# A change to a kernel

A Trainium2 kernel in raw Bass. Each change is traced through the code before it is run; then its result is given, and at the end why.

## The inputs

From the reference program:

~~~python
D_MODEL = 2048
BATCH = 1
SEQ = 128
DEPTH = 4
DEC_BATCH = 1
DEC_SEQ = 256
PAST_LEN = 128
GRID_W = 64
N_MIXERS = 3
N_A = (DEPTH + 2) // 3
N_B = (DEPTH + 1) // 3
N_C = DEPTH // 3
NORM_EPS = 1e-6
MLA_HEADS = 16
QK_NOPE = 128
QK_ROPE = 64
V_HEAD = 128
KV_LORA = 512
MLA_WIDTH = MLA_HEADS * V_HEAD
MLA_NQ = MLA_HEADS * (QK_NOPE + QK_ROPE)
MLA_IN = MLA_NQ + KV_LORA + QK_ROPE + MLA_WIDTH
ROPE_BASE = 10000.0
Q_BLOCK = 128
S5_WIDTH = D_MODEL
S5_GROUP = 16
S5_GROUPS = S5_WIDTH // S5_GROUP
S5_STATE = 64
DT_MIN = 1e-3
DT_MAX = 1e-1
GLA_HEADS = 4
GLA_DK = D_MODEL // 2 // GLA_HEADS
GLA_DV = D_MODEL // GLA_HEADS
GATE_RANK = 16
GATE_NORM = 16.0
GLA_CHUNK = 64
GLA_NK = GLA_HEADS * GLA_DK
GLA_NV = GLA_HEADS * GLA_DV
GLA_IN = 2 * GLA_NK + 2 * GLA_NV + 2 * GATE_RANK
kernel_name = "hybrid_diffusion_mla_s5_gla_step"
~~~

## The kernel

This version passes the check below. Parts that the changes do not touch are left out, as marked.

~~~python
from contextlib import ExitStack
import numpy as np
import concourse.bass as bass
from concourse import mybir
ALU = mybir.AluOpType
ACT = mybir.ActivationFunctionType
AX = mybir.AxisListType
F32 = mybir.dt.float32
U32 = mybir.dt.uint32
F32R = mybir.dt.float32r
P = 128
D = 2048
# ... lines 13 to 20 left out
GC = 512
# ... lines 22 to 26 left out
SG, SC, SN, ST = 128, 16, 64, 8
SCH = TOK // ST
SCX = CTX // ST
GH, GDK, GDV, GRANK, GCH = 4, 256, 512, 16, 64
# ... lines 31 to 38 left out
HB, SLICE = 16, 752
# ... lines 40 to 62 left out
def layer_jobs(layers):
    jobs = []
    for l in layers:
        jobs += {
            0: [(f"q{l}", 8, 384), (f"ckv{l}", 1, GC), (f"krope{l}", 1, ROPE), (f"gate{l}", 4, GC), (f"ukv{l}", 2, GC),
                (f"out{l}", 4, GC)],
            1: [(f"{name}{l}", 4, GC) for name in ("u", "gate", "glu", "out")],
            2: [(f"glr{l}", 1, 2 * GRANK)] + [(f"{name}{l}", n, GC) for name, n in GLA_ORDER] + [(f"out{l}", 4, GC)],
        }[l % 3]
    return jobs
def banks_used(name):
    if name[:3] in ("ckv", "out") or name[0] == "v" or (name[0] == "q" and name[1:].isdigit()):
# ... lines 75 to 80 left out
def ada_after(layers):
    at, n = {}, ADA_START
    for l in layers:
        if l + 1 < DEPTH:
            hosts = {0: [("q", 8), ("ckv", 1), ("gate", 4), ("out", 3)], 1: [("u", 4), ("gate", 4), ("glu", 4)],
# ... lines 86 to 109 left out
def build(nc, ins, outs, consts, layers=range(DEPTH)):
    ctx = ExitStack()
    with ctx:
# ... lines 113 to 116 left out
        raw = sb("raw", [P, 4, 4, GC])
        with nc.sbuf_tensor("w_hi", [P, 2, 4, GC], F32R) as w_hi, nc.sbuf_tensor("w_lo", [P, 2, 4, GC], F32R) as w_lo:
            pass
        mrow = sb("mrow", [P, 8 * 2 * GC])
# ... lines 121 to 133 left out
        ADA_AFTER = ada_after(layers)
# ... lines 135 to 156 left out
        ada_used = sem("ada_used")
# ... lines 158 to 176 left out
        class Stages:
            def __init__(self, eng):
                self.eng, self.n = eng, 0
            def at(self, name):
                assert stage_names[self.n] == name, (stage_names[self.n], name)
                self.eng.drain().then_inc(stage_done, 1)
                self.n += 1
                self.eng.wait_ge(stage_done, 3 * self.n)
# ... lines 185 to 188 left out
        def chunk_landed(eng, name, g, s):
            r = RING[name, g, s]
            eng.wait_ge(landed[r % 4], 16 * (r // 4 + 1))
        def chunk_summed(eng, n):
            name, g, s = dense[n]
            if s == 3 and banks_used(name):
                eng.wait_ge(sums_ready, SUMS[name, g] + banks_used(name))
            else:
                eng.wait_ge(chunk_used, sum(k[2] < 3 or not banks_used(k[0]) for k in dense[:n + 1]))
        def raw_of(name, g, s):
            return raw[:, RING[name, g, s] % 4, :, :]
        def load_chunk(sp, name, g, s, src, cols):
            r = RING[name, g, s]
            if r >= 4:
                before, n, q = ring[r - 4]
                if before == "ada":
                    sp.wait_ge(ada_used, 4 * n + q + 1)
                else:
                    sp.wait_ge(lo_ready, chunk(before, n, q) + 1)
            nc.sync.dma_start(raw_of(name, g, s)[:, :, 0:cols], src).then_inc(landed[r % 4], 16)
        def load_ada(sp, a, s):
            wv = w["ada_w"][a // ADA_LAYER].rearrange("(s k p) n -> s p k n", k=4, p=P)
            col = (a % ADA_LAYER) * GC
            load_chunk(sp, "ada", a, s, wv[s, :, :, col:col + GC], GC)
        def load_part(sp, name, g, s, src, cols):
            load_chunk(sp, name, g, s, src, cols)
            if (name, g) in ADA_AFTER:
                load_ada(sp, ADA_AFTER[name, g], s)
        def load_job(sp, name, groups, weight, col0, cols=GC):
            load_parts(sp, name, weight, col0, cols, 0, 4 * groups)
        def load_parts(sp, name, weight, col0, cols, first, end):
            wv = weight.rearrange("(s k p) n -> s p k n", k=4, p=P)
# ... lines 221 to 227 stand in the diff
                for m in range(banks_used(name)):
                    if s == 0 and taken_before(name, g, m):
                        pe.wait_ge(bank_taken[m], taken_before(name, g, m))
                    if s == 0 and bank_wait:
                        bank_wait(m)
                    for k in range(4):
                        kt = 4 * s + k
                        first, last = kt == 0, kt == KT - 1
                        if tiles is not None:
                            width = tiles[m]
                            at = sum(tiles[:m])
                            for n, (wp, hp) in enumerate(((w_hi, hT_hi), (w_hi, hT_lo), (w_lo, hT_hi))):
                                mm = nc.tensor.matmul(banks[m][0:width, 0:TOK], wp[:, slot, k, at:at + width],
                                                      hp[:, kt, :], start=(first and n == 0), stop=(last and n == 2))
                        else:
                            for n, (hp, wp) in enumerate(((hT_hi, w_hi), (hT_hi, w_lo), (hT_lo, w_hi))):
                                mm = nc.tensor.matmul(banks[m][:, 0:cols], hp[:, kt, m * P:(m + 1) * P],
                                                      wp[:, slot, k, 0:cols],
                                                      start=(first and n == 0), stop=(last and n == 2))
                    if s == 3:
# ... lines 248 to 253 stand in the diff
                    between(s)
        def pe_ada_part(pe, a, s):
            if s == 0 and a and a - 1 not in ADA_TURNED_APART:
                pe_ada_turn(pe, a - 1)
            chunk_landed(pe, "ada", a, s)
            for k in range(4):
                at = 2 * (4 * s + k)
                mm = nc.tensor.matmul(banks[4][32 * k:32 * k + 32, :], silu_pad[:, at:at + 32], raw_of("ada", a, s)[:, k, :],
                                      start=(s == 0), stop=(s == 3), skip_group_check=True)
            mm.then_inc(ada_used, 1)
        def pe_ada(pe, a):
            for s in range(4):
                pe_ada_part(pe, a, s)
        def pe_ada_turn(pe, a):
            pe.wait_ge(ada_copied, a + 1)
            if a - 1 in ADA_READ:
                pe.wait_ge(ada_turned, a + ada_reads(a))
            for j in range(4):
                at = 8 * (a % ADA_LAYER) + 2 * j
                nc.tensor.matmul(banks[5][:, at:at + 2], ada_rows(a)[:, j * P:(j + 1) * P], ada_pick, start=True, stop=True)
            nc.tensor.drain().then_inc(ada_turned, 1)
        def ada_reads(a):
            return sum(r < a for r in ADA_READ)
        def ada_rows(a):
            at = [place for end, place in ((8, 6144), (21, 22240), (24, 12800), (32, 12288), (36, 19200), (48, 12928)) if a < end]
            return view(at[0], GC)
        def act_ada(a):
            nc.scalar.wait_ge(ada_used, 4 * (a + 1))
            if a == ADA_START:
                nc.scalar.wait_ge(x_saved, 16)
            act_copy(ada_rows(a), banks[4][:, :])
            nc.scalar.drain().then_inc(ada_copied, 1)
# ... lines 286 to 293 left out
        def split_chunk(eng, name, g, s):
            cols = [j[2] for j in jobs if j[0] == name][0]
            n = chunk(name, g, s)
            raw_ = raw_of(name, g, s)
            if cols == 384:
                parts = [(slice(0, 256), 0, NOPE), (slice(256, 384), NOPE, NOPE + ROPE)]
                src = raw_[:, :, 0:cols].rearrange("p k (h n) -> p k h n", h=2)
                pick = lambda to, out, a, b: (to[:, n % 2, :, out].rearrange("p k (h n) -> p k h n", h=2), src[:, :, :, a:b])
            elif cols == ROPE:
                parts = [(slice(d * ROPE, (d + 1) * ROPE), 0, ROPE) for d in range(2)]
                pick = lambda to, out, a, b: (to[:, n % 2, :, out], raw_[:, :, a:b])
            else:
                parts = [(slice(0, cols), 0, cols)]
                pick = lambda to, out, a, b: (to[:, n % 2, :, out], raw_[:, :, a:b])
            if eng == "act":
                chunk_landed(nc.scalar, name, g, s)
                if n >= 2:
                    chunk_summed(nc.scalar, n - 2)
                for part in parts:
                    dst, src_ = pick(w_hi, *part)
                    nc.scalar.activation(dst, src_, ACT.Copy)
                nc.scalar.drain().then_inc(hi_ready, 1)
            else:
                nc.vector.wait_ge(hi_ready, n + 1)
                for part in parts:
                    dst, src_ = pick(w_lo, *part)
                    nc.vector.tensor_tensor(dst, src_, pick(w_hi, *part)[0], ALU.subtract)
                nc.vector.drain().then_inc(lo_ready, 1)
        def split_next(eng, name, g):
# ... lines 323 to 345 stand in the diff
                act_ada(ADA_AFTER[name, groups - 1])
        def bank_ready(eng, name, g, m):
            eng.wait_ge(sums_ready, SUMS[name, g] + m + 1)
        def bank_free(eng, m):
            eng.drain().then_inc(bank_taken[m], 1)
        h_splits = {"act": 0, "dve": 0}
        def split_h(eng, quarters=range(4), h32=h32):
            for q in quarters:
                k = slice(4 * q, 4 * q + 4)
                h_splits[eng] += 1
                if eng == "act":
                    nc.scalar.activation(hT_hi[:, k, :], h32[:, k, :], ACT.Copy)
                    nc.scalar.drain().then_inc(h_hi_ready, 1)
                else:
                    nc.vector.wait_ge(h_hi_ready, h_splits[eng])
                    nc.vector.tensor_tensor(hT_lo[:, k, :], h32[:, k, :], hT_hi[:, k, :], ALU.subtract)
        def act_copy(out, in_):
            return nc.scalar.activation(out, in_, ACT.Copy)
        VEC = {"c_ctx": (0, 0), "c": (0, 16), "b_glu": (0, 32), "d": (0, 48), "norm_pre": (0, 64),
               "norm_post": (1, 0), "gla_b_g": (1, 64), "ada0": (2, 0), "ada1": (3, 0)}
        rows_v = view(6656, 4, P)
        def vec(name, at=0, n=16):
            tile_, col = VEC[name]
# ... lines 369 to 432 left out
                for k in range(8 * half, 8 * half + 8):
                    for t in range(NT):
                        nc.tensor.transpose(banks[k % 8][:, t * P:(t + 1) * P], xn[:, t, k * P:(k + 1) * P],
                                            ident[:, :])
                st.at(f"norm{l}.turned{half}")
                st.at(f"norm{l}.copied{half}")
            st.at(f"norm{l}.split")
        def pe_spread_gate(pe, l):
            pe.wait_ge(gates_ready, parked(l))
            for c in range(2):
                for k in range(KT):
                    nc.tensor.matmul(banks[c * 4 + k // 4][:, (k % 4) * P:(k % 4 + 1) * P],
                                     G_small[:, k, c:c + 1].broadcast_to([P, P]), ident[:, :],
                                     start=True, stop=True)
        def pe_out(pe, st, l):
            st.at(f"out{l}.gate_copied")
            def last_turned(s):
                if l == 0 and s == 0:
                    pe_ada_turn(pe, 23)
            for g in range(4):
                group_sums(pe, f"out{l}", g, None, between=last_turned if g == 3 else None)
            st.at(f"out{l}.projected")
            st.at(f"out{l}.stats")
# ... lines 456 to 470 stand in the diff
            if l == 0:
                pe_ada_turn(pe, 20)
            st.at(f"mix{l}.projected")
            st.at(f"mix{l}.kv_rstd")
            st.at(f"mix{l}.kv_normed")
            for kt in range(4):
                for t in range(4):
                    nc.tensor.transpose(banks[kt][:, t * P:(t + 1) * P], ckv_sb[:, t, kt * P:(kt + 1) * P], ident[:, :])
            nc.tensor.transpose(banks[4][:, TOK:KEYS], kr_sb[:, 3, :], ident[:, :])
            nc.tensor.transpose(banks[4][:, 0:ROPE], krT[0:ROPE, 0:CTX], ident[0:ROPE, 0:ROPE])
            st.at(f"mix{l}.kv_transposed")
            st.at(f"mix{l}.kv_copied")
            for j in range(9):
                src = qr[:, j, CTX:TOK] if j < 8 else krT[:, CTX:TOK]
                nc.tensor.matmul(banks[j // 2][:, (j % 2) * LAT:(j % 2 + 1) * LAT], swap_t, src, start=True, stop=True)
            st.at(f"mix{l}.rotated")
            st.at(f"mix{l}.roped")
            pe_attention(pe, st, l)
        def seen(t):
            return (0, CTX) if t == 0 else (CTX, KEYS)
        kv_ready = sem("kv_ready")
        kv_copied = sem("kv_copied")
        scores_ready = sem("scores_ready")
# ... lines 494 to 498 left out
        def split_pair(eng, l, pair):
            if pair < 8:
                split_chunk(eng, f"ukv{l}", pair // 4, pair % 4)
            else:
                split_next(eng, f"ukv{l}", 1)
        def score_bank(h, t):
            return banks[2 * (h % 2) + (t == 2)][:, 384:512] if t == 0 else banks[2 * (h % 2) + (t == 2)][:, 0:384]
        def copy_piece(eng, l, pair, j):
            unit, copy = {"act": (nc.scalar, act_copy), "dve": (nc.vector, nc.vector.tensor_copy)}[eng]
            if j % 2 != (eng == "dve"):
# ... lines 509 to 585 left out
        def act_program(act):
# ... lines 587 to 593 left out
            for a in range(ADA_START):
                act_ada(a)
# ... lines 596 to 601 left out
            split_next("act", None, 0)
# ... lines 603 to 622 left out
        def act_out(act, st, l):
# ... lines 624 to 626 left out
            def write(g):
                for t in range(NT):
                    bank_ready(nc.scalar, f"out{l}", g, t)
                    act_copy(o_sb[:, t, g * GC:(g + 1) * GC], banks[t][:, :])
                    nc.scalar.activation(sq_junk[:, t * GC:(t + 1) * GC], banks[t][:, :], ACT.Square,
                                         accum_out=ss_parts[:, t, g:g + 1])
                    bank_free(nc.scalar, t)
            stream("act", f"out{l}", write)
            st.at(f"out{l}.projected")
            st.at(f"out{l}.stats")
            nc.scalar.activation(rs, ss, ACT.Sqrt, scale=1.0 / D, bias=eps_c)
            st.at(f"out{l}.rstd")
            if l != layers[-1]:
                for t in range(NT):
                    act.wait_ge(x_added, NT * (parked(l) - 1) + t + 1)
                    nc.scalar.activation(sq_junk, x[:, t, :], ACT.Square, accum_out=ss[:, t:t + 1])
                    nc.scalar.drain()
            st.at(f"out{l}.added")
        def act_mla(act, st, l):
            def q_write(g):
                for m in range(2):
                    bank_ready(nc.scalar, f"q{l}", g, m)
                    act_copy(qn[:, 2 * g + m, :], banks[m][:, 0:TOK])
                    bank_free(nc.scalar, m)
# ... lines 651 to 657 stand in the diff
                    act.wait_ge(s5_w_stored, 16 * HB)
                    act.wait_ge(s5_k_done, HB)
                    act.wait_ge(s5_k_stored, 16 * ST * HB)
                    for n in range(2):
                        act.wait_ge(s5_ca_stored[n], 16 * HB)
                for t in range(NT):
# ... lines 664 to 670 stand in the diff
                    bank_ready(nc.scalar, f"gate{l}", g, m)
                    nc.scalar.activation(gateT[:, 4 * g + m, :], banks[m][:, 0:TOK], ACT.Silu)
                    bank_free(nc.scalar, m)
            stream("act", f"gate{l}", gate_write)
            for t in range(NT):
                nc.scalar.activation(qn_junk, ckv_sb[:, t, :], ACT.Square, accum_out=ss[:, t:t + 1])
                nc.scalar.drain()
            nc.scalar.activation(rs, ss, ACT.Sqrt, scale=1.0 / LORA, bias=eps_c)
            st.at(f"mix{l}.projected")
            st.at(f"mix{l}.kv_rstd")
            st.at(f"mix{l}.kv_normed")
            st.at(f"mix{l}.kv_transposed")
            for kt in range(4):
                act_copy(ckv_hi[:, kt, :], banks[kt][:, :])
                nc.scalar.drain().then_inc(ckv_hi_ready, 1)
            st.at(f"mix{l}.kv_copied")
            st.at(f"mix{l}.rotated")
            st.at(f"mix{l}.roped")
            base = 16 * nth(l)
            def exps(h):
                act.wait_ge(maxes_ready, base + h + 1)
                for t in range(3):
                    a, b = seen(t)
# ... lines 694 to 713 left out
        def dve_program(dve):
# ... lines 715 to 728 left out
            split_next("dve", None, 0)
# ... lines 730 to 758 left out
        def dve_out(dve, st, l):
# ... lines 760 to 765 left out
            stream("dve", f"out{l}", None, last_read)
# ... lines 767 to 780 left out
        def dve_mla(dve, st, l):
            def q_write(g):
# ... lines 783 to 785 left out
            def prepare(g, s):
                if l == 0:
                    dve_s5_prepare(dve, 4 * g + s - 1)
                    if (g, s) == (5, 1):
                        dve_ada(11, ((0, 32, 48),))
            stream("dve", f"q{l}", q_write, prepare)
            stream("dve", f"ckv{l}", None, lambda g, s: prepare(8, s))
# ... lines 793 to 797 left out
            stream("dve", f"krope{l}", krope_write)
            stream("dve", f"gate{l}")
# ... lines 800 to 930 left out
        def pe_gla(pe, st, l):
# ... lines 932 to 952 left out
            def turning(h):
                def between(s):
                    if s < 2:
                        pe_turn_o(pe, h, 2 * s)
                        pe_turn_o(pe, h, 2 * s + 1)
                return between
            group_sums(pe, f"glr{l}", 0, [2 * GRANK])
            group_sums(pe, f"qa{l}", 0, [P] * 4, between=qa_between)
            group_sums(pe, f"ka{l}", 0, [P] * 4, between=ka_between)
            for g in range(2):
                group_sums(pe, f"va{l}", g, None)
            pe_unit(pe, l, 0)
            group_sums(pe, f"r0_{l}", 0, [P] * 4, bank_wait=after_unit(0))
            pe_unit(pe, l, 1)
            group_sums(pe, f"r1_{l}", 0, [P] * 4, bank_wait=after_unit(1), between=turning(0))
            group_sums(pe, f"qb{l}", 0, [P] * 4, between=turning(1))
            group_sums(pe, f"kb{l}", 0, [P] * 4)
            for g in range(2):
                group_sums(pe, f"vb{l}", g, None)
            pe_unit(pe, l, 2)
            group_sums(pe, f"r2_{l}", 0, [P] * 4, bank_wait=after_unit(2))
            pe_unit(pe, l, 3)
            group_sums(pe, f"r3_{l}", 0, [P] * 4, bank_wait=after_unit(3), between=turning(2))
# ... lines 976 to 1052 left out
        def act_gla(act, st, l):
            def qk_write(name, which, h):
                def write(g):
# ... lines 1056 to 1061 left out
                return write
            def v_write(name):
                def write(g):
# ... lines 1065 to 1068 left out
                return write
            def r_write(h):
                def write(g):
# ... lines 1072 to 1076 left out
                return write
# ... lines 1078 to 1084 left out
            def decays(h, d):
# ... lines 1086 to 1091 left out
                late = g_kd[d][:, :, :, sh * GCH:(sh + 1) * GCH]
                nc.scalar.activation(late, late, ACT.Exp, scale=S)
# ... lines 1094 to 1096 left out
            def head_decays(h, group):
                def between(g, s):
                    if g == group and s == 2:
                        decays(h, 0)
                    if g == group and s == 3:
                        decays(h, 1)
                return between
# ... lines 1104 to 1114 left out
            stream("act", f"glr{l}")
            stream("act", f"qa{l}", qk_write("qa", 0, 0))
            stream("act", f"ka{l}", qk_write("ka", 1, 0), ka_between)
            stream("act", f"va{l}", v_write("va"), va_between)
            act_unit(act, 0)
            stream("act", f"r0_{l}", r_write(0), head_decays(1, 0))
            act_unit(act, 1)
            stream("act", f"r1_{l}", r_write(1))
            stream("act", f"qb{l}", qk_write("qb", 0, 2))
            stream("act", f"kb{l}", qk_write("kb", 1, 2))
            stream("act", f"vb{l}", v_write("vb"), head_decays(2, 1))
            act_unit(act, 2)
            stream("act", f"r2_{l}", r_write(2), head_decays(3, 0))
            act_unit(act, 3)
            stream("act", f"r3_{l}", r_write(3))
# ... lines 1130 to 1150 left out
        def dve_gla(dve, st, l):
# ... lines 1152 to 1157 left out
            def qk_write(name, which, h):
                def write(g):
# ... lines 1160 to 1165 left out
                return write
            def v_write(name):
                def write(g):
# ... lines 1169 to 1171 left out
                return write
# ... lines 1173 to 1200 left out
            def exponents(h, d):
                b, _, tiles = halves(h, d)
# ... lines 1203 to 1207 left out
                late = g_kd[d][:, :, :, sh * GCH:(sh + 1) * GCH].rearrange("p t j c -> p j t c")
                v.tensor_tensor(late, b[:, :, tiles, sh, edge:edge + 1].broadcast_to([P, 2, 2, GCH]), b[:, :, tiles, sh, :], ALU.subtract)
                v.drain().then_inc(g_cum_ready, 1)
            def decayed(h, d):
                _, k, tiles = halves(h, d)
# ... lines 1213 to 1222 left out
                v.tensor_tensor(kd[:, :, :, sh, :], kd[:, :, :, sh, :], k[:, :, tiles, sh, :], ALU.mult)
# ... lines 1224 to 1227 left out
                v.tensor_tensor(kd[:, :, :, fh, :], g_kda[d][:, :, tiles, :],
                                dn[:, :, tiles, sh:sh + 1].broadcast_to([P, 2, 2, GCH]), ALU.mult)
# ... lines 1230 to 1235 left out
            def prepare(h, s):
                if s == 2:
                    exponents(h, 0)
                if s == 3:
                    decayed(h, 0)
                    exponents(h, 1)
                if s == 4:
                    decayed(h, 1)
# ... lines 1244 to 1259 left out
            def va_between(g, s):
# ... lines 1261 to 1273 left out
                if g == 1:
                    prepare(0, s)
            stream("dve", f"glr{l}", glr_write)
            stream("dve", f"qa{l}", qk_write("qa", 0, 0), qa_between)
            stream("dve", f"ka{l}", qk_write("ka", 1, 0), ka_between)
            stream("dve", f"va{l}", v_write("va"), va_between)
            dve_unit(dve, 0)
            stream("dve", f"r0_{l}", None, lambda g, s: prepare(1, s))
            dve_unit(dve, 1)
            stream("dve", f"r1_{l}", None, lambda g, s: gate(0, s - 1) if s < 3 else None)
            stream("dve", f"qb{l}", qk_write("qb", 0, 2), lambda g, s: gate(1, s - 1) if s < 3 else None)
            stream("dve", f"kb{l}", qk_write("kb", 1, 2))
            stream("dve", f"vb{l}", v_write("vb"), lambda g, s: prepare(2, s) if g == 1 else None)
            dve_unit(dve, 2)
            stream("dve", f"r2_{l}", None, lambda g, s: prepare(3, s))
            dve_unit(dve, 3)
            stream("dve", f"r3_{l}", None, lambda g, s: gate(2, s - 1) if s < 3 else None)
# ... lines 1291 to 1369 left out
        bcp = scratch[:, 0:HB * SLICE].rearrange("p (b n) -> p b n", b=HB)
# ... lines 1371 to 1406 left out
        bc_dram = nc.dram_tensor("s5_slices_dram", (P, HB, SLICE), F32, kind="Internal").ap()
        wbt_dram = nc.dram_tensor("s5_in_dram", (16, P, 2048), F32, kind="Internal").ap()
        ca_dram = nc.dram_tensor("s5_out_dram", (HB, P, 2, 2, 4, 128), F32, kind="Internal").ap()
        k_dram = nc.dram_tensor("s5_k_dram", (HB, ST, SC, 8, 128), F32, kind="Internal").ap()
# ... lines 1411 to 1423 left out
        FILL_C, FILL_POW, FILL_B = 0, 8, 12
# ... lines 1425 to 1428 left out
        def pe_s5_fills(pe, a):
            for f in FILL_AFTER[a]:
# ... lines 1431 to 1439 left out
                if f < FILL_POW:
                    r, d, k = f // 4, f // 2 % 2, f % 2
                    for t in range(8):
                        for g2 in range(2):
                            cols = ident[:, :].rearrange("p (a h q) -> p a h q", h=2, q=SC)[:, :, g2, :]
                            mm = nc.tensor.matmul(bank[g2 * 64:(g2 + 1) * 64, t * 64:(t + 1) * 64], rowc[:, r, d, 8 * k + t, :], cols,
# ... lines 1446 to 1455 left out
        def take_b(eng, copy, f):
            eng.wait_ge(fill_ready, f + 1)
            r, q = (f - FILL_B) // 4, 4 * ((f - FILL_B) % 4)
            got = fill_bank(f)[:, :].rearrange("p (a d b g) -> p a d b g", a=4, d=2, b=HB)
# ... lines 1460 to 1483 left out
        def dve_s5_fills(dve):
            v = nc.vector
            for f in range(FILL_POW, FILL_B):
                dve.wait_ge(fill_ready, f + 1)
                r, late, bank = (f - FILL_POW) // 2, (f - FILL_POW) % 2, fill_bank(f)
                if late:
# ... lines 1490 to 1495 left out
                got = bank[:, :].rearrange("p (m d b g) -> p m d b g", m=4, d=2, b=HB)
                for d in range(2):
                    for at, n in ((POWERS_IN, 7), (POWERS_OUT, 8)):
# ... lines 1499 to 1501 left out
                        m = min(4, n - 4 * late)
                        to = to[:, 4 * late:4 * late + m] if up else to[:, ::-1][:, 4 * late:4 * late + m]
# ... lines 1504 to 1529 left out
        def dve_s5_poles(dve):
# ... lines 1531 to 1570 left out
            v.tensor_tensor(f_re, tr, a_re, ALU.mult)
            v.tensor_tensor(tp[:, 0:P], pr[:, 1, 1, :], a_im, ALU.mult)
            v.tensor_tensor(f_im, pr[:, 1, 1, :], a_re, ALU.mult)
            v.tensor_tensor(tp[:, P:2 * P], tr, a_im, ALU.mult)
            v.drain()
            v.tensor_tensor(f_re, f_re, tp[:, 0:P], ALU.add)
            v.tensor_tensor(f_im, f_im, tp[:, P:2 * P], ALU.subtract)
            v.drain()
            v.tensor_tensor(f_re, f_re, den, ALU.mult)
            v.tensor_tensor(f_im, f_im, den, ALU.mult)
            v.drain()
            for lo, n in ((1, 1), (1, 2), (1, 4)):
                by = n
                def pow_(r, k0, k):
                    return pr[:, r, k0:k0 + k, :]
                def rep_(r):
                    return pr[:, r, by:by + 1, :].broadcast_to([P, n, P])
                cmul(pow_(0, n + 1, n), pow_(1, n + 1, n), pow_(0, 1, n), pow_(1, 1, n), rep_(0), rep_(1),
                     tp[:, 0:n * P].rearrange("p (k n) -> p k n", k=n))
            v.drain().then_inc(powers_ready, 1)
            dve.wait_ge(b_rows_in, 16 * 2)
            fb = [f.unsqueeze(2).broadcast_to([P, P, SC]) for f in (f_re, f_im)]
            rb = [rowb[:, r, :].rearrange("p (n q) -> p n q", q=SC) for r in range(2)]
# ... lines 1594 to 1611 stand in the diff
            if n % 2 and n < 2 * HB:
                dve_s5_out_weights(dve, n // 2)
            elif n % 2 == 0 and n < 2 * HB:
                dve_s5_in_weights(dve, n // 2)
        def powered(out, t, hb, at, factors, n, d):
            whole = bc[hb % 2]
            f = whole[:, factors + 128 * d:factors + 128 * d + 128].rearrange("p (a q) -> p a q", q=SC)
            f = f.unsqueeze(2).broadcast_to([P, 8, n, SC])
            for r, to in enumerate((out, t)):
                first = at + 8 * n * d + 4 * n * r
                powers = whole[:, first:first + 4 * n].unsqueeze(1).unsqueeze(3).broadcast_to([P, 2, 4 * n, SC])
                nc.vector.tensor_tensor(to, powers, f, ALU.mult)
        def dve_s5_in_weights(dve, hb):
            v = nc.vector
            if hb == 0:
                dve.wait_ge(x_saved, 16)
                v.memset(bd, 0.0)
                v.memset(signs[:, 0:1], 1.0)
                v.memset(signs[:, 1:2], -1.0)
            dve.wait_ge(bc_in[hb % 2], 16 * (hb // 2 + 1))
            if hb:
                dve.wait_ge(s5_turned, 4 * hb)
            v.drain()
# ... lines 1635 to 1644 left out
                last = v.tensor_tensor(im, im, t[:, 0], ALU.add)
            last.then_inc(s5_w_ready, 1)
        def dve_s5_out_weights(dve, hb):
            v = nc.vector
            if hb >= 2:
                dve.wait_ge(s5_ca_stored[hb % 2], 16 * 2 * (hb // 2))
            v.drain()
            ca_ = [ca[hb % 2][:, d, :, :, :].rearrange("p r g (j q) -> p (r g) j q", q=SC) for d in range(2)]
            for d in range(2):
                powered(ca_[d][:, :, 1 - d:9 - d, :], s5_t[d].rearrange("p (a j q) -> p a j q", a=8, q=SC),
                        hb, POWERS_OUT, 256, 8, d)
                at = 256 + 128 * d
                v.tensor_tensor(ca[hb % 2][:, d, :, :, 128 * d:128 * d + SC],
                                bc[hb % 2][:, at:at + 128].rearrange("p (r g q) -> p r g q", r=2, g=4),
                                signs.unsqueeze(2).unsqueeze(3).broadcast_to([P, 2, 4, SC]), ALU.mult)
            v.drain()
            for d in range(2):
                t = s5_t[d].rearrange("p (r g n) -> p r g n", r=2, g=4)
                re, im = [ca[hb % 2][:, d, r, :, SC - 16 * d:144 - 16 * d] for r in range(2)]
                v.tensor_tensor(re, re, t[:, 1], ALU.subtract)
                last = v.scalar_tensor_tensor(out=im, in0=im, scalar=-1.0, in1=t[:, 0], op0=ALU.mult, op1=ALU.subtract)
            last.then_inc(s5_c_ready, 1)
        def dve_s5_kernels(dve, hb):
# ... lines 1668 to 1676 stand in the diff
                    for r in range(2):
                        at = (2 * d + r) * P
                        mm = nc.tensor.transpose(banks[6 + g % 2][:, at:at + P], wb[:, d, r, g, :], ident[:, :])
                mm.then_inc(s5_turned, 1)
        def pe_s5_kernels(pe, hb):
            pe.wait_ge(s5_c_ready, hb + 1)
            pe.wait_ge(s5_bd_ready, hb + 1)
            if hb:
                pe.wait_ge(s5_k_done, hb)
            for d, q0, c0 in ((1, 1, 0), (0, 0, 112)):
                for r in range(2):
                    for g in range(4):
                        mm = nc.tensor.matmul(banks[3][32 * g:32 * g + 32, c0:c0 + 128], bd[:, d, r, g, :],
# ... lines 1690 to 1697 stand in the diff
                act_copy(wbt[:, g, :, :, :].rearrange("p h c n -> p c h n"),
                         banks[6 + g % 2][:, :].rearrange("p (c h n) -> p c h n", c=4, h=2)).then_inc(s5_turned_copied, 1)
        def act_s5_blocks(act, hb):
            act.wait_ge(bc_in[hb % 2], 16 * (hb // 2 + 1))
            act.wait_ge(s5_w_ready, hb + 1)
            for g2 in range(2):
                rows = slice(64 * g2, 64 * g2 + 64)
                cp = act_copy(bd.rearrange("p d r g n -> p (d r g) n")[rows, :, 16 * g2:16 * g2 + 16],
                              bc[hb % 2][rows, 0:256].rearrange("p (a q) -> p a q", q=SC))
            cp.then_inc(s5_bd_ready, 1)
        def act_s5_kernels(act, hb):
            act.wait_ge(s5_k_ready, hb + 1)
            if hb:
                act.wait_ge(s5_k_stored, 16 * ST * hb)
            act_copy(kw.rearrange("p (a n) -> p a n", a=2)[:, :, 0:112], banks[3][:, 0:256].rearrange("p (a n) -> p a n", a=2)[:, :, 0:112])\
                .then_inc(s5_k_copied, 1)
        def pool_load_slice(hb):
            nc.gpsimd.dma_start(bc[hb % 2], bc_dram[:, hb, :]).then_inc(bc_in[hb % 2], 16)
        def pool_s5_slices(pool):
            for eng in ("act", "dve"):
                pool.wait_ge(fill_taken[eng], FILL_TAKER.count(eng))
            nc.gpsimd.dma_start(bc_dram.rearrange("p b n -> p (b n)"), scratch[:, 0:HB * SLICE]).then_inc(bc_stored, 16)
            pool.wait_ge(bc_stored, 16)
            for hb in range(2):
# ... lines 1722 to 1727 stand in the diff
                                        ca[hb % 2][:, d, :, :, q0 * SC:q0 * SC + 128].rearrange("p r g n -> p (r g) n"))\
                        .then_inc(s5_ca_stored[hb % 2], 16)
# ... lines 1730 to 1737 stand in the diff
            pool.wait_ge(s5_w_stored, 16 * HB)
            pool.wait_ge(s5_k_stored, 16 * ST * HB)
            for n in range(2):
                pool.wait_ge(s5_ca_stored[n], 16 * HB)
        def pool_s5_kernels(pool, hb):
            pool.wait_ge(s5_k_done, hb + 1)
            for j in range(ST):
                nc.gpsimd.dma_start(k_dram[hb, j].rearrange("q g n -> g q n"), kw[:, (7 - j) * SC:(7 - j) * SC + 128])\
                    .then_inc(s5_k_stored, 16)
        hs = [view(at, 50, 2, 2, 32) for at in (6400, 0)]
        s5_gateT = view(0, KT, TOK)
        s5_uT = view(6144, KT, TOK)
        SCE = SCH + 2
        s5_u = view(12800, SG, SCE)
        s5_z = view(12800, KT, TOK)
        s5_gate_back = view(6400, KT, TOK)
        scan_t = view(19200, 2, 2, 2, 64)
        st_rows = view(22272, 256)
        st_out = st_rows
        spare = view(20224, 2048)
        wk = [spare] + [hT_words[:, n * 2048:(n + 1) * 2048] for n in range(3)]
        cak = [v_.rearrange("p (d r g n) -> p d r g n", d=2, g=4, r=2)
               for v_ in (x_words[:, 0:2048], x_words[:, 2048:4096], x_words[:, 4096:6144], spare)]
# ... lines 1761 to 1818 left out
        def sp_s5(sp, l):
            sp.wait_ge(x_saved, 16 * parked(l))
            for k in range(16):
                if k == 0:
                    sp.wait_ge(s5_w_stored, 16 * HB)
# ... lines 1824 to 1828 left out
            for k in range(16):
                if k == 0:
                    sp.wait_ge(s5_k_stored, 16 * ST * HB)
                    for n in range(2):
                        sp.wait_ge(s5_ca_stored[n], 16 * HB)
# ... lines 1834 to 1842 left out
        def pe_s5(pe, st, l):
            for name in ("u", "gate"):
                for g in range(4):
                    group_sums(pe, f"{name}{l}", g, [P] * 4)
# ... lines 1847 to 1868 left out
            for g in range(4):
                group_sums(pe, f"glu{l}", g, [P] * 4)
# ... lines 1871 to 1930 left out
        def act_s5(act, st, l):
# ... lines 1932 to 1937 left out
            stream("act", f"u{l}", u_write)
# ... lines 1939 to 1944 left out
            stream("act", f"gate{l}", gate_write)
# ... lines 1946 to 1974 left out
            stream("act", f"glu{l}", glu_write)
# ... lines 1976 to 2019 left out
        def dve_s5(dve, st, l):
# ... lines 2021 to 2027 left out
            stream("dve", f"u{l}", u_write)
            v.drain().then_inc(u_evacuated, 1)
            stream("dve", f"gate{l}")
# ... lines 2031 to 2052 left out
            stream("dve", f"glu{l}")
# ... lines 2054 to 2115 left out
        def sp_program(sp):
# ... lines 2117 to 2119 left out
            for l in layers:
                j = l // 3
                if l % 3 == 0:
                    w_in = w["mla_w_in"][j]
                    load_job(sp, f"q{l}", 8, w_in, 0, 2 * (NOPE + ROPE))
                    load_job(sp, f"ckv{l}", 1, w_in, NQ)
# ... lines 2126 to 2128 left out
                    for pair in range(8):
                        load_part(sp, f"ukv{l}", pair // 4, pair % 4, uk[:, :, pair * GC:(pair + 1) * GC], GC)
                    load_job(sp, f"out{l}", 4, w["mla_w_out"][j], 0)
                if l % 3 == 1:
                    load_job(sp, f"u{l}", 4, w["s5_w_in"][j], 0)
                    load_job(sp, f"gate{l}", 4, w["s5_w_in"][j], D)
                    load_parts(sp, f"glu{l}", w["s5_w_glu"][j], 0, GC, 0, 2)
                    sp_s5(sp, l)
                    load_parts(sp, f"glu{l}", w["s5_w_glu"][j], 0, GC, 2, 16)
                    load_job(sp, f"out{l}", 4, w["s5_w_out"][j], 0)
                if l % 3 == 2:
                    w_in = w["gla_w_in"][j]
                    load_job(sp, f"glr{l}", 1, w_in, 2 * GH * GDK + 2 * D, 2 * GRANK)
                    for pair, name in enumerate("ab"):
                        load_job(sp, f"q{name}{l}", 1, w_in, pair * GC)
                        load_job(sp, f"k{name}{l}", 1, w_in, GH * GDK + pair * GC)
                        load_job(sp, f"v{name}{l}", 2, w_in, 2 * GH * GDK + 2 * pair * GC)
                        for h in (2 * pair, 2 * pair + 1):
                            load_job(sp, f"r{h}_{l}", 1, w_in, 2 * GH * GDK + D + h * GC)
# ... lines 2148 to 2171 left out
~~~

## The check

Each version is built for the chip and then run in the instruction-level simulator with its race detector on. The run must end, and the outputs must be finite and agree with the reference within bounds. A version can fail by a data race, a semaphore race, a deadlock, NaN or inf, wrong values, a read of memory that it has not written, or a refusal by the build. The simulator fills memory that was never written with NaN and refuses most reads of bytes that still belong to an earlier tile.

## Change 1, to the kernel above

~~~diff
--- before.py
+++ after.py
@@ -221,7 +221,7 @@
             for n in range(first, end):
                 g, s = n // 4, n % 4
                 load_part(sp, name, g, s, wv[s, :, :, col0 + g * cols:col0 + (g + 1) * cols], cols)
-        def group_sums(pe, name, g, tiles, cols=GC, bank_wait=None, between=None):
+        def group_sums(pe, name, g, tiles, cols=GC, bank_wait=None, between=None, ahead=None):
             for s in range(4):
                 pe.wait_ge(lo_ready, chunk(name, g, s) + 1)
                 slot = chunk(name, g, s) % 2
@@ -248,6 +248,8 @@
                         mm.then_inc(sums_ready, 1)
                 if s < 3:
                     mm.then_inc(chunk_used, 1)
+                if ahead:
+                    ahead(s)
                 if (name, g) in ADA_AFTER:
                     pe_ada_part(pe, ADA_AFTER[name, g], s)
                 if between:
@@ -323,23 +325,20 @@
             n = chunk(name, g, 3) + 1 if name else 0
             if n < len(dense):
                 split_chunk(eng, *dense[n])
-        def stream(eng, name, write=None, between=None):
+        def stream(eng, name, write=None, between=None, ahead=None):
             groups = [j[1] for j in jobs if j[0] == name][0]
             for g in range(groups):
-                split_chunk(eng, name, g, 1)
-                if eng == "act" and (name, g - 1) in ADA_AFTER:
-                    act_ada(ADA_AFTER[name, g - 1])
-                if between:
-                    between(g, 1)
-                split_chunk(eng, name, g, 2)
-                if between:
-                    between(g, 2)
-                split_chunk(eng, name, g, 3)
-                if between:
-                    between(g, 3)
-                split_next(eng, name, g)
-                if between:
-                    between(g, 4)
+                for s in range(1, 5):
+                    if ahead:
+                        ahead(g, s)
+                    if s < 4:
+                        split_chunk(eng, name, g, s)
+                    else:
+                        split_next(eng, name, g)
+                    if s == 1 and eng == "act" and (name, g - 1) in ADA_AFTER:
+                        act_ada(ADA_AFTER[name, g - 1])
+                    if between:
+                        between(g, s)
                 if write:
                     write(g)
             if eng == "act" and (name, groups - 1) in ADA_AFTER:
@@ -456,15 +455,17 @@
             st.at(f"out{l}.rstd")
             st.at(f"out{l}.added")
         def pe_mla(pe, st, l):
-            def prepare(g):
-                def between(s):
-                    pe_s5_prepare(pe, 4 * g + s)
+            def ahead(g):
+                def step(s):
                     if (g, s) == (4, 0):
                         pe_ada_turn(pe, 11)
-                return between if l == 0 else None
+                    pe_s5_ahead(pe, 4 * g + s)
+                return step if l == 0 else None
+            def between(g):
+                return (lambda s: pe_s5_between(pe, 4 * g + s)) if l == 0 else None
             for g in range(8):
-                group_sums(pe, f"q{l}", g, [P] * 3, between=prepare(g))
-            group_sums(pe, f"ckv{l}", 0, None, between=prepare(8))
+                group_sums(pe, f"q{l}", g, [P] * 3, between=between(g), ahead=ahead(g))
+            group_sums(pe, f"ckv{l}", 0, None, between=between(8), ahead=ahead(8))
             group_sums(pe, f"krope{l}", 0, [P])
             for g in range(4):
                 group_sums(pe, f"gate{l}", g, [P] * 4)
@@ -651,7 +652,10 @@
             def prepare(g, s):
                 if l == 0:
                     act_s5_prepare(act, 4 * g + s - 1)
-            stream("act", f"q{l}", q_write, prepare)
+            def ahead(g, s):
+                if l == 0:
+                    act_s5_ahead(act, 4 * g + s - 1)
+            stream("act", f"q{l}", q_write, prepare, ahead)
             act.wait_ge(x_saved, 16 * parked(l))
             def ckv_write(g):
                 if l == 0:
@@ -664,7 +668,7 @@
                     bank_ready(nc.scalar, f"ckv{l}", g, t)
                     act_copy(ckv_sb[:, t, :], banks[t][:, :])
                     bank_free(nc.scalar, t)
-            stream("act", f"ckv{l}", ckv_write, lambda g, s: prepare(8, s))
+            stream("act", f"ckv{l}", ckv_write, lambda g, s: prepare(8, s), lambda g, s: ahead(8, s))
             stream("act", f"krope{l}")
             def gate_write(g):
                 for m in range(4):
@@ -1594,18 +1598,24 @@
             bb = [bbar[:, r, :].rearrange("p (n q) -> p n q", q=SC) for r in range(2)]
             cmul(bb[0], bb[1], fb[0], fb[1], rb[0], rb[1], bb_t)
             v.drain().then_inc(bbar_ready, 1)
-        def pe_s5_prepare(pe, n):
+        def pe_s5_ahead(pe, n):
             if n % 2 and n < 2 * HB:
-                pe_s5_turn(pe, n // 2)
+                pe_s5_turn(pe, n // 2, 0)
+        def pe_s5_between(pe, n):
+            if n % 2 and n < 2 * HB:
+                pe_s5_turn(pe, n // 2, 1)
             elif n % 2 == 0 and 2 <= n <= 2 * HB:
                 pe_s5_kernels(pe, n // 2 - 1)
+        def act_s5_ahead(act, n):
+            if n % 2 == 0 and 2 <= n <= 2 * HB:
+                act_s5_turned(act, n // 2 - 1, 0)
         def act_s5_prepare(act, n):
             if n % 2 and 3 <= n <= 2 * HB + 1:
                 act_s5_kernels(act, n // 2 - 1)
             if n % 2 and n < 2 * HB:
                 act_s5_blocks(act, n // 2)
             elif n % 2 == 0 and 2 <= n <= 2 * HB:
-                act_s5_turned(act, n // 2 - 1)
+                act_s5_turned(act, n // 2 - 1, 1)
         def dve_s5_prepare(dve, n):
             if n % 2 and 3 <= n <= 2 * HB + 1:
                 dve_s5_kernels(dve, n // 2 - 1)
@@ -1668,9 +1678,9 @@
             dve.wait_ge(s5_k_copied, hb + 1)
             nc.vector.scalar_tensor_tensor(out=kw[:, 112:128], in0=diag, scalar=vec("d", hb, 1), in1=banks[3][:, 112:128],
                                            op0=ALU.mult, op1=ALU.add).then_inc(s5_k_done, 1)
-        def pe_s5_turn(pe, hb):
+        def pe_s5_turn(pe, hb, late):
             pe.wait_ge(s5_w_ready, hb + 1)
-            for g in range(4):
+            for g in (2 * late, 2 * late + 1):
                 if 4 * hb + g >= 2:
                     pe.wait_ge(s5_turned_copied, 4 * hb + g - 1)
                 for d in range(2):
@@ -1690,8 +1700,8 @@
                                               ca[hb % 2][:, d, r, g, q0 * SC:q0 * SC + 128],
                                               start=(d == 1 and r == 0), stop=(d == 0 and r == 1), skip_group_check=True)
             mm.then_inc(s5_k_ready, 1)
-        def act_s5_turned(act, hb):
-            for g in range(4):
+        def act_s5_turned(act, hb, late):
+            for g in (2 * late, 2 * late + 1):
                 act.wait_ge(s5_turned, 4 * hb + g + 1)
                 if hb and g == 0:
                     act.wait_ge(s5_w_stored, 16 * hb)
@@ -1722,6 +1732,8 @@
                 pool_load_slice(hb)
         def pool_s5_prepare(pool):
             for hb in range(HB):
+                if hb:
+                    pool_s5_kernels(pool, hb - 1)
                 pool.wait_ge(s5_c_ready, hb + 1)
                 for d, q0 in ((0, 1), (1, 0)):
                     nc.gpsimd.dma_start(ca_dram[hb, :, d].rearrange("p r g n -> p (r g) n"),
@@ -1730,8 +1742,6 @@
                 if hb + 2 < HB:
                     pool.wait_ge(s5_bd_ready, hb + 1)
                     pool_load_slice(hb + 2)
-                if hb:
-                    pool_s5_kernels(pool, hb - 1)
                 pool.wait_ge(s5_turned_copied, 4 * hb + 4)
                 nc.gpsimd.dma_start(wbt_dram[hb], wbt.rearrange("p g h c n -> p (g h c n)")).then_inc(s5_w_stored, 16)
             pool_s5_kernels(pool, HB - 1)
~~~

### Trace

1. Hunks in order.
 - `group_sums`: new `ahead(s)` call after the sums of chunk s, before `pe_ada_part`.
 - `stream`: unrolled body becomes a loop over s = 1..4, with `ahead(g, s)` before each split.
 - `pe_mla`: `prepare` becomes `ahead` and `between`; `pe_ada_turn(pe, 11)` moves into `ahead` (banks 4, 5, `ada_copied`, `ada_turned`).
 - `act_mla`: passes `ahead` for q and ckv.
 - `pe_s5_ahead`, `pe_s5_between`, `act_s5_ahead`: new dispatchers.
 - `pe_s5_turn`, `act_s5_turned`: split into g in {0, 1} and {2, 3} (banks 6, 7, `wbt`, `s5_turned`, `s5_turned_copied`).
 - `pool_s5_prepare`: `pool_s5_kernels(hb - 1)` moves to the top of the trip.

2. Does the rewritten `stream` keep the old order without `ahead`? For s = 1 it does split, `act_ada`, `between`; for s = 2 and 3 split, `between`; for s = 4 `split_next`, `between`; then `write`. That is the old sequence, so every job but q and ckv on ACT is unchanged, and DVE everywhere.

3. Are all g covered once? `(2 * late, 2 * late + 1)` gives 0, 1 and 2, 3. On PE, n = 4g + s; odd n < 32 calls half 0 in `ahead` and half 1 in `between`, hb = n // 2 = 0..15. On ACT, n = 4g + s - 1; even n from 2 to 32 calls half 0 in `ahead` and half 1 in `between`, hb = n // 2 - 1 = 0..15. At n = 32 the ckv stream supplies (8, 1) to both callbacks. On PE the n = 32 call is kernels(15). Totals: 64 increments of each semaphore, in g order.

4. Banks 6 and 7. The g-th transpose set waits `s5_turned_copied >= 4 * hb + g - 1`. For hb = 3: g = 0 needs 11, g = 1 needs 12, g = 2 needs 13, g = 3 needs 14. Count 13 is the copy of g = 0, the last reader of bank 6. What runs between the halves on PE is `pe_ada_part`, writing bank 4. No bank is shared, and the copies are ordered by the waits.

5. Could the PE and ACT halves wait for each other? First trips: PE n = 1 sums chunk 1, half 0 of hb 0 waits only `s5_w_ready >= 1`, then the ada part, then half 1 waits count 1. ACT reaches its n = 2 `ahead` after n = 1: blocks(0), which wants `s5_w_ready >= 1`. DVE gives that at its n = 0, after splitting chunk 1 and waiting for `x_saved` and `bc_in`; neither visible wait counts ada uses. ACT n = 2 half 0 waits `s5_turned` 1 and 2, both from PE half 0. It increments 1 and 2, and PE half 1 proceeds.

6. Middle trip hb = 7. PE n = 15 half 0 needs copied 27 and 28: ACT n = 14 `between`, turned(6, 1). It needs `s5_w_ready >= 8`: DVE n = 14, which waits `s5_turned >= 28`, from PE n = 13 half 1, which waits copied 25 and 26 from ACT n = 14 `ahead`. That `ahead` needs `s5_turned` 25 and 26, from PE n = 13 half 0. The chain only goes backwards.

7. ACT now waits earlier for `s5_w_stored >= 16 * hb`, before splitting chunk 2hb + 3. For hb = 7 that needs the Pool store of hb 6: k_done 6 (DVE n = 13), c_ready 7 (DVE n = 13), bd_ready 7 (ACT n = 13), copied 28 (ACT n = 14). ACT is at n = 16, so all of them precede it. `wbt` is protected, since the g = 0 wait sits in half 0 ahead of every write.

8. Ring and ada. Could delaying the ada part behind half 0 stall a load that half 0 needs? With q and ada chunks alternating, chunk 17's slot was chunk 15, released by `lo_ready`; ada (12, 0) follows ada (11, 2), used at PE n = 14. Half 0 at n = 15 needs ACT only through n = 14, whose split is chunk 15. No load needed there sits behind ada (11, 3). Half 1 waits for ACT n = 16 `ahead`, but the ada part has already run.

9. The group boundary at n = 15: ACT must do `write(3)` before n = 16. `bank_ready` for q needs `sums_ready`, incremented at s = 3 before `ahead`. DVE's bank similarly. It closes.

10. `pe_ada_turn(pe, 11)` at (4, 0): it waits `ada_copied >= 12`, from `act_ada(11)` at ACT (4, 1), after turned(7, 0) and the split of chunk 17. turned(7, 0) needs PE half 0 at n = 15, done; chunk 17 needs chunk 15 summed, done; `act_ada(11)` needs `ada_used >= 48`, reached at n = 15. So it ends. Placed before the ada part, the wait also orders bank 4's copy ahead of its next `start`. The contents of `ADA_TURNED_APART` and `ADA_READ` are left out. Its neighbour kernels(7) moved behind it and needs only c_ready, bd_ready and k_done, none of which waits on that kernel. DVE's `dve_ada(11, ...)` comes only at (5, 1).

11. End of q: `act_ada` for q group 7 precedes the ckv stream and needs PE's ada part at n = 31, which runs before half 1. PE half 1 needs copied 61, from ACT n = 32 `ahead`, after that `act_ada`. Had the ada part followed half 1 there would be a cycle; it does not. kernels(15) at n = 32 uses bank 3; ckv writes one bank per t of `range(NT)`. The value of NT is left out, but this placement is unchanged.

12. Pool. Kernel stores of hb - 1 wait k_done hb, made by DVE at n = 2hb + 1 just before out_weights(hb) makes c_ready hb + 1, for which Pool waited first in the old order. So the new first wait is met sooner than the old one. `load_chunk` is not involved. `pool_load_slice(hb + 2)` still follows c_ready and bd_ready of hb, so `bc[hb % 2]` has lost its readers. ca stores still follow c_ready; `kw` is still freed by ACT's `s5_k_stored` wait, now met earlier. The stores of a trip cannot mix with the next trip's, because ACT waits for the full 128 * hb before writing `kw`.

13. bd: blocks(hb) overwrites it after act_s5_kernels(hb - 1) waits `s5_k_ready >= hb`, unchanged. wb: DVE's wait for `s5_turned >= 4 * hb` spans both halves. As the Trainium skill's PSUM page states, guarding by bank with increments on the engine instruction itself is the safe form; `mm.then_inc` and the copy's `then_inc` are that.

14. Weighing: operands and shapes are unchanged, counts match, and no cycle was found. The riskiest new access is PE's transposes of g = 2 into bank 6 after the interposed ada part; `pe.wait_ge(s5_turned_copied, 4 * hb + g - 1)` closes it. The remaining doubt is in unseen lines (the ada lists, other callers of the renamed functions). The forecast is a pass.

Verdict before the run: it passes the check (chance of passing: 87 in 100).

### Result

The version passed the check. It also gave the right result on a Trainium2 chip.

## Why change 1 passed

A near version failed with a data race:

~~~text
PsumBankConflict: PSUM bank conflict (core 0): PE WRITE(bank4) and the earlier Activation READ(bank4) both use PSUM bank 4, partitions 0-31, and nothing orders them: the earlier instruction is Activation instruction #155 and engine PE is only synchronized with Activation instructions through #152.
Prior Instruction I-18651 : ACT Activation wait:S[ada_used]>=48 out=[dt.float32@arena_set+22240:[[22816, 128], [1, 512]]] in=[dt.float32@bank4_set:[[512, 128], [1, 512]], 0, 1, 0] func=ActivationFunctionType.Copy 
[cut]
~~~

From that version to this one:

~~~diff
--- before.py
+++ after.py
@@ -457,11 +457,11 @@
         def pe_mla(pe, st, l):
             def ahead(g):
-                return (lambda s: pe_s5_ahead(pe, 4 * g + s)) if l == 0 else None
-            def between(g):
                 def step(s):
-                    pe_s5_between(pe, 4 * g + s)
                     if (g, s) == (4, 0):
                         pe_ada_turn(pe, 11)
+                    pe_s5_ahead(pe, 4 * g + s)
                 return step if l == 0 else None
+            def between(g):
+                return (lambda s: pe_s5_between(pe, 4 * g + s)) if l == 0 else None
             for g in range(8):
                 group_sums(pe, f"q{l}", g, [P] * 3, between=between(g), ahead=ahead(g))
~~~

The weakest place is bank 4 at the q group boundary. `act_ada(11)` reads it at ACT (4, 1). PE's next `pe_ada_part`, at (4, 0), overwrites it with `start=(s == 0)`.

In the old kernel, `pe_s5_turn` at n = 15 waited `s5_turned_copied` up to 4 * 7 + 3 - 1 = 30. ACT made counts 29 and 30 in `between` at (4, 1), after `act_ada`. That wait ordered the read by accident. Now those copies sit in `ahead`, before the split and `act_ada`, so count 30 proves nothing about the read.

Calling `pe_ada_turn(pe, 11)` from `ahead` restores the order: `pe.wait_ge(ada_copied, a + 1)` needs 12 and precedes `pe_ada_part`.

The near version made that call from `between`, after the write. Its message names ACT's `wait:S[ada_used]>=48`, which is 4 * 12, so a = 11, writing at 22240 as `ada_rows(11)` does. PE was synchronized only through #152, with the read at #155; #152 is likely the second half-0 copy, with two split parts between.

The rule comes from the message and the PSUM page: two engines may not touch one bank and quadrant unordered. The near version on a chip: not run.

The trace in hindsight. The forecast was right. Step 10 decided it: "the wait also orders bank 4's copy ahead of its next `start`". Recounted: copied 27 and 28 for half 0 at n = 15, 61 (then 62) for half 1 at n = 31, and `ada_copied` 12 all agree with the code.

Step 14 put the main risk on bank 6, while the near version broke on bank 4. The trace also did not notice that moving half the copies removed the old protection at count 30.

The run settles the doubt about left-out `ADA_TURNED_APART` in step 10, and NT in step 11, for this version. That 11 belongs to that list is likely, since the near version had no earlier turn.

To carry over. When a producer's semaphore increments move earlier in its queue, list the other reads that the consumer's wait used to cover, and check that each one, here ACT's read of bank 4, has its own wait before the next write to that bank.
